# A change to a kernel

A Trainium2 kernel in raw Bass. Each change is traced through the code before it is run; then its result is given, and at the end why.

## The inputs

From the reference program:

~~~python
D_MODEL = 1024
BATCH = 1
SEQ = 256
DEPTH = 2
HEAD_DIM = 64
N_GROUP_HEADS = D_MODEL // (4 * HEAD_DIM)
N_SB_HEADS = N_GROUP_HEADS
N_GLA_HEADS = N_GROUP_HEADS
N_DIL_HEADS = N_GROUP_HEADS
N_FOX_HEADS = N_GROUP_HEADS
N_MIX_HEADS = N_SB_HEADS + N_GLA_HEADS + N_DIL_HEADS + N_FOX_HEADS
GLA_KEY_DIM = HEAD_DIM // 2
GLA_GATE_RANK = 16
GLA_GATE_TAU = 16.0
GLA_CHUNK = 16
DIL_PAIRS = ((128, 1), (512, 4), (2048, 16))
DIL_BLOCK = 128
Q_BLOCK = 128
PEER_HEADS = 8
PEER_N_KEYS = 128
PEER_N_EXPERTS = PEER_N_KEYS * PEER_N_KEYS
PEER_QUERY_DIM = 256
PEER_TOPK = 16
PEER_TOKEN_BLOCK = 128
NORM_EPS = 1e-6
GROUP_W = N_GROUP_HEADS * HEAD_DIM
GLA_QK_W = N_GLA_HEADS * GLA_KEY_DIM
IN_SPLITS = (GROUP_W, GROUP_W, GROUP_W,
             GLA_QK_W, GLA_QK_W, GROUP_W, GROUP_W, GLA_GATE_RANK,
             GROUP_W, GROUP_W, GROUP_W,
             GROUP_W, GROUP_W, GROUP_W, N_FOX_HEADS)
PROJ_W = sum(IN_SPLITS)
_drawn_inputs = setup_inputs
def setup_inputs(seed: int = 0) -> dict:
    key = jax.random.key(seed)
    ks = jax.random.split(key, 14)
    f32 = jnp.float32
    x = jax.random.normal(ks[0], (BATCH, SEQ, D_MODEL), f32)
    norm_mix_g = 1.0 + 0.02 * jax.random.normal(ks[1], (DEPTH, D_MODEL), f32)
    w_in = jax.random.normal(ks[2], (DEPTH, D_MODEL, PROJ_W), f32) * D_MODEL ** -0.5
    w_gla_up = jax.random.normal(ks[3], (DEPTH, GLA_GATE_RANK, GLA_QK_W), f32) * GLA_GATE_RANK ** -0.5
    b_gla = 0.1 * jax.random.normal(ks[4], (DEPTH, GLA_QK_W), f32)
    b_fox = 3.0 + 0.1 * jax.random.normal(ks[5], (DEPTH, N_FOX_HEADS), f32)
    head_norm_g = 1.0 + 0.02 * jax.random.normal(ks[6], (DEPTH, N_MIX_HEADS, HEAD_DIM), f32)
    w_out = jax.random.normal(ks[7], (DEPTH, N_MIX_HEADS * HEAD_DIM, D_MODEL), f32) * (N_MIX_HEADS * HEAD_DIM) ** -0.5
    norm_ffn_g = 1.0 + 0.02 * jax.random.normal(ks[8], (DEPTH, D_MODEL), f32)
    w_peer_q = jax.random.normal(ks[9], (DEPTH, D_MODEL, PEER_HEADS * PEER_QUERY_DIM), f32) * D_MODEL ** -0.5
    peer_sub_keys = jax.random.normal(ks[10], (DEPTH, PEER_HEADS, 2, PEER_N_KEYS, PEER_QUERY_DIM // 2), f32) * (PEER_QUERY_DIM // 2) ** -0.5
    peer_u = jax.random.normal(ks[11], (DEPTH, PEER_N_EXPERTS, D_MODEL), f32) * D_MODEL ** -0.5
    peer_v = 0.25 * jax.random.normal(ks[12], (DEPTH, PEER_N_EXPERTS, D_MODEL), f32)
    norm_final_g = 1.0 + 0.02 * jax.random.normal(ks[13], (D_MODEL,), f32)
    return {'x': x, 'norm_mix_g': norm_mix_g, 'w_in': w_in, 'w_gla_up': w_gla_up, 'b_gla': b_gla,
            'b_fox': b_fox, 'head_norm_g': head_norm_g, 'w_out': w_out, 'norm_ffn_g': norm_ffn_g,
            'w_peer_q': w_peer_q, 'peer_sub_keys': peer_sub_keys, 'peer_u': peer_u, 'peer_v': peer_v,
            'norm_final_g': norm_final_g}
def setup_inputs(seed=0):
    import zlib
    import numpy as np
    out = dict(_drawn_inputs(seed))
    spreads = {}
    factors = {'b_gla': 3.005, 'norm_ffn_g': 2.881, 'norm_final_g': 2.754}
    for name, (base, spread) in spreads.items():
        noise = np.random.default_rng([zlib.crc32(name.encode()), seed]).standard_normal(out[name].shape)
        drawn = base * np.exp(spread * noise) if base else spread * noise
        out[name] = jnp.asarray(drawn.astype(out[name].dtype))
    for name, factor in factors.items():
        out[name] = (out[name] * factor).astype(out[name].dtype)
    return out
~~~

## The kernel

This version passes the check below. Parts that the changes do not touch are left out, as marked.

~~~python
from contextlib import ExitStack
import numpy as np
import concourse.bass as bass
from concourse import mybir
ALU = mybir.AluOpType
ACT = mybir.ActivationFunctionType
AX = mybir.AxisListType
F32 = mybir.dt.float32
BF16 = mybir.dt.bfloat16
F32R = mybir.dt.float32r
U32 = mybir.dt.uint32
P = 128
T = 256
NTB = T // P
D = 1024
KT = D // P
DEPTH = 2
EPS = 1e-6
HD = 64
HV = HD + 1
NH = 16
GH = 4
DK = 32
CH = 32
NCH = T // CH
TAU = 16.0
RANK = 16
FOX0 = 32
SMALL = FOX0 + GH
HEADS = 8
TOPK = 16
NK = 128
HK = HEADS * TOPK
NEG = -1e30
LOWEST = -3.0e38
SLOTS = 4
CF = 1024
C_IN, C_OUT, C_PQ = 24, 8, 16
IN_T = 14
EARLY = 36
LATE = NK - EARLY
M_OUT, M_PQ, M_EARLY = C_IN, C_IN + C_OUT, C_IN + C_OUT + C_PQ
M_DENSE = M_EARLY + EARLY
M_FIRST = M_DENSE + EARLY
M_STEP = M_FIRST + 1
CARDS = M_EARLY + 2 * NK
SPLITS = CARDS - EARLY
assert CARDS % SLOTS == 0 and EARLY % SLOTS == 0 and M_EARLY % SLOTS == 0
STEP_PAIRS = (LATE - 2) // 2
SIDE = {}
_at = 0
for _name, _n in (("subk", 2 * HEADS * NK), ("small", KT * SMALL), ("up", P), ("b_gla", 1), ("b_fox", 1),
                  ("g_mix", KT), ("g_head", KT), ("g_ffn", KT)):
    SIDE[_name] = (_at, _at + _n)
    _at += _n
SIDE_F = _at
MC = {}
# ... lines 58 to 62 left out
MC_F = _at
KQ = 3 * P
CHOFF = [sum(CH * (c + 1) for c in range(n)) for n in range(NCH + 1)]
GROUPS = T // 4
# ... lines 67 to 70 left out
    def put(name, a):
        s, e = MC[name]
        mc[:a.shape[0], s:e] = a.reshape(a.shape[0], -1)
# ... lines 74 to 91 left out
def build(nc, x_in, stream, side_in, mixc_in, fixed_in, gfin_in, out):
    with ExitStack() as ctx:
        def sb(name, cols, dt=F32):
            return ctx.enter_context(nc.sbuf_tensor(name, [P, cols], dt))
        def sem(name):
            return ctx.enter_context(nc.semaphore(name))
        X = sb("X", NTB * D)[:].rearrange("p (b d) -> p b d", b=NTB)
        HTH = sb("HTH", KT * T, F32R)[:].rearrange("p (k t) -> p k t", k=KT)
        HTL = sb("HTL", KT * T, F32R)[:].rearrange("p (k t) -> p k t", k=KT)
        REG = sb("REG", NK * T)
        RING = sb("RING", SLOTS * CF)[:].rearrange("p (s c) -> p s c", s=SLOTS)
        CH_ = sb("CARD_HIGH", SLOTS * CF, F32R)[:].rearrange("p (s c) -> p s c", s=SLOTS)
        CL_ = sb("CARD_LOW", SLOTS * CF, F32R)[:].rearrange("p (s c) -> p s c", s=SLOTS)
        WH = sb("WH", 2 * T, F32R)[:].rearrange("p (b t) -> p b t", b=2)
        WL = sb("WL", 2 * T, F32R)[:].rearrange("p (b t) -> p b t", b=2)
        SIDEB = sb("SIDEB", SIDE_F)
        FIX = sb("FIX", 2 * P)
        ROUTE = sb("ROUTE", 2 * T, BF16)[:].rearrange("p (a t) -> p a t", a=2)
        GATE = sb("GATE", T)
        IOTA4 = sb("IOTA4", 4 * NK, BF16)[:].rearrange("p (n t) -> p n t", t=4)
        OHB = [sb(f"OHB{n}", 8 * NK, BF16)[:].rearrange("p (a n t) -> p a n t", a=2, t=4) for n in range(2)]
        TINY = sb("TINY", 260)
        psum = ctx.enter_context(nc.psum_tensor("psum", [P, 8, 512], F32))
        ident = FIX[:, 0:P]
        iota = FIX[:, P:2 * P]
        def side(name):
            s, e = SIDE[name]
            return SIDEB[:, s:e]
        subk = side("subk").rearrange("p (c n) -> p c n", n=NK)
        wsmall = side("small").rearrange("p (k c) -> p k c", k=KT)
        at = [0]
        top = [NK * T - 2 * KT * T]
        def reg(n):
            at[0] += n
            assert at[0] <= top[0]
            return REG[:, at[0] - n:at[0]]
        mixc = reg(MC_F)
        def mc(name):
            s, e = MC[name]
            return mixc[:, s:e]
        XN = REG[:, NK * T - NTB * D:].rearrange("p (b d) -> p b d", b=NTB)
        HT = REG[:, NK * T - 2 * NTB * D:NK * T - NTB * D].rearrange("p (k t) -> p k t", k=KT)
        GFIN = REG[:, 0:D]
        QK = reg(14 * T).rearrange("p (c t) -> p c t", t=T)
        AQ, AK, BQ, BK, CQ, CK, DQ, DKEY = 0, 2, 4, 5, 6, 8, 10, 12
        VN = reg(NTB * NH * HV).rearrange("p (b h v) -> p b h v", b=NTB, h=NH)
        RN = reg(NTB * T).rearrange("p (b c) -> p b c", b=NTB)
        SIG = reg(NTB * T).rearrange("p (b c) -> p b c", b=NTB)
        GDT = reg(T)
        GLY, GLA_A, GLC, GLQ = reg(T), reg(T), reg(T), reg(T)
        FOXY, FOXA, FOXC = reg(T), reg(T), reg(T)
        KDEC = reg(CHOFF[NCH])
        PT = [reg(GH * KQ).rearrange("p (h c) -> p h c", h=GH) for _ in range(4)]
        scores_at = at[0]
        SA, SB_, SC, SD = [reg(GH * KQ).rearrange("p (h c) -> p h c", h=GH) for _ in range(4)]
        OALL = reg(NTB * NH * HV).rearrange("p (b h v) -> p b h v", b=NTB, h=NH)
        OSQ = REG[:, scores_at:scores_at + NTB * D].rearrange("p (b h v) -> p b h v", b=NTB, h=NH)
        OT = REG[:, scores_at + 2 * GH * KQ:scores_at + 2 * GH * KQ + KT * T].rearrange("p (k t) -> p k t", k=KT)
        ONRM = XN
        at[0], top[0] = EARLY * T, NK * T
        QRY = reg(2 * HEADS * T).rearrange("p (c t) -> p c t", t=T)
        SCO = reg(NTB * 2 * HEADS * NK).rearrange("p (b c n) -> p b c n", b=NTB, n=NK)
        SCO2 = reg(2 * HEADS * NK).rearrange("p (c n) -> p c n", n=NK)
        CAND = reg(HEADS * 256).rearrange("p (h n) -> p h n", h=HEADS)
        CAND2 = reg(HEADS * 256).rearrange("p (h n) -> p h n", h=HEADS)
        PICK = reg(HEADS * 256).rearrange("p (h k a) -> p h k a", h=HEADS, k=TOPK)
        PICK2 = reg(HEADS * 256).rearrange("p (h k a) -> p h k a", h=HEADS, k=TOPK)
        TOPV = reg(2 * HK).rearrange("p (c k) -> p c k", k=TOPK)
        TOPI = reg(2 * HK).bitcast(U32).rearrange("p (c k) -> p c k", k=TOPK)
        TOPF = reg(2 * HK).rearrange("p (h c k) -> p h c k", c=2, k=TOPK)
        BEST = reg(HK).rearrange("p (h k) -> p h k", k=TOPK)
        POS = reg(HK).bitcast(U32).rearrange("p (h k) -> p h k", k=TOPK)
        POSA = reg(2 * HK).bitcast(U32).rearrange("p (c h k) -> p c h k", c=2, k=TOPK)
        POSF = reg(2 * HK).rearrange("p (c h k) -> p c h k", c=2, k=TOPK)
        CHOSEN = reg(NTB * 3 * HK).rearrange("p (b a c) -> p b a c", b=NTB, a=3)
        GSH = reg(NTB * HK).rearrange("p (b h k) -> p b h k", b=NTB, k=TOPK)
        G = REG[:, :].rearrange("p (j t) -> p j t", t=T)
        XF = X.rearrange("p b d -> p (b d)")
        OH = [t.rearrange("p (a t n) -> p a t n", a=2, t=4)
              for t in (XF[:, 0:D], XF[:, D:], SIDEB[:, 0:D], SIDEB[:, D:2 * D])]
        GEL = XF[:, 0:2 * T].rearrange("p (b t) -> p b t", b=2)
        SUMSQ, VAR, RS0, RT1 = TINY[:, 0:2], TINY[:, 2:4], TINY[:, 4:6], TINY[:, 6:8]
        RSTD = TINY[:, 8:10]
        RMID, NRMID = TINY[:, 16:16 + NCH], TINY[:, 24:24 + NCH]
        MAXN = TINY[:, 32:48].rearrange("p (g b h) -> p g b h", g=2, b=NTB)
        RDEN = TINY[:, 48:64].rearrange("p (b h) -> p b h", b=NTB)
        HSS, HVAR, HR0, HR1, HRS = [TINY[:, 64 + 32 * n:96 + 32 * n] for n in range(5)]
        GSUM = TINY[:, 224:240].rearrange("p (b h) -> p b h", b=NTB)
        GREC = TINY[:, 240:256].rearrange("p (b h) -> p b h", b=NTB)
        card_loaded = [sem(f"card_loaded{n}") for n in range(SLOTS)]
        high_ready = sem("high_ready")
        split_ready = sem("split_ready")
        card_used = sem("card_used")
        early_read = sem("early_read")
# ... lines 186 to 254 left out
        onehot_j = sem("onehot_j")
        early_low = sem("early_low")
        gate_copied = sem("gate_copied")
        gate_done = sem("gate_done")
# ... lines 259 to 266 left out
        def _(sp):
            def load(l, first, r, slot):
                sp.dma_start(RING[:, slot, :], stream[l * CARDS + first + r * SLOTS + slot])\
                    .then_inc(card_loaded[slot], 16)
            with sp.Fori(0, DEPTH) as l:
                with sp.Fori(0, M_EARLY // SLOTS + 1) as r:
                    for slot in range(SLOTS):
                        sp.wait_ge(split_ready, l * SPLITS + r * SLOTS + slot + 1)
                        load(l, 0, r, slot)
                with sp.Fori(0, EARLY // SLOTS) as r:
                    for slot in range(SLOTS):
                        sp.wait_ge(early_low, l * EARLY + r * SLOTS + slot + 1)
                        load(l, M_EARLY + SLOTS, r, slot)
                with sp.Fori(0, (CARDS - M_DENSE - SLOTS) // SLOTS) as r:
                    for slot in range(SLOTS):
                        sp.wait_ge(split_ready, l * SPLITS + SLOTS + M_EARLY + r * SLOTS + slot + 1)
                        load(l, M_DENSE + SLOTS, r, slot)
            sp.wait_ge(y_ready, 1)
            sp.dma_start(out.rearrange("a (b p) d -> p (a b) d", p=P), XN).then_inc(stored, 16)
            sp.wait_ge(stored, 16)
        @block.gpsimd
        def _(pool):
            with pool.Fori(0, DEPTH) as l:
                with pool.Fori(0, EARLY // SLOTS) as r:
                    for s in range(SLOTS):
                        pool.wait_ge(high_ready, l * CARDS + M_EARLY + r * SLOTS + s + 1)
                        pool.tensor_tensor(CL_[:, s, :], RING[:, s, :], CH_[:, s, :].bitcast(F32),
                                           ALU.subtract).then_inc(early_low, 1)
                with pool.Fori(0, GROUPS // 4) as r:
                    for s in range(4):
                        pool.wait_ge(onehot_equal, l * GROUPS + r * 4 + s + 1)
                        gates = GATE[:, bass.ds(r * 16 + s * 4, 4)].unsqueeze(2).to_broadcast([P, 4, NK])
                        pool.tensor_tensor(OH[s][:, 0], OHB[s % 2][:, 0].rearrange("p n t -> p t n"), gates,
                                           ALU.mult).then_inc(onehot_i, 1)
        @block.scalar
        def _(act):
            def rough_rsqrt(dst, tmp, src):
                act.activation(tmp, src, ACT.Ln)
                act.drain()
                return act.activation(dst, tmp, ACT.Exp, scale=-0.5)
            def norm_stats(n):
                for b in range(NTB):
                    last = act.activation(XN[:, b, :], X[:, b, :], ACT.Square, accum_out=SUMSQ[:, b:b + 1])
                last.then_inc(sumsq_done, 1)
                act.wait_ge(var_ready, n + 1)
                rough_rsqrt(RS0, RT1, VAR).then_inc(rstd_rough, 1)
            def softplus_tail(dst, src):
                act.activation(dst, src, ACT.Abs)
                act.drain()
                act.activation(dst, dst, ACT.Exp, scale=-1.0)
                act.drain()
                return act.activation(dst, dst, ACT.Ln, bias=1.0)
            def high(l, m, r=0):
                act.wait_ge(card_loaded[m % SLOTS], l * (16 * CARDS // SLOTS) + 16 * (m // SLOTS) + 16 * r + 16)
                if m >= SLOTS:
                    act.wait_ge(card_used, l * CARDS + m - SLOTS + 1 + SLOTS * r)
                act.copy(CH_[:, m % SLOTS, :], RING[:, m % SLOTS, :]).then_inc(high_ready, 1)
            act.dma_start(X, x_in.rearrange("a (b p) d -> p (a b) d", p=P)).then_inc(x_new, 16)
            act.dma_start(FIX[:, :], fixed_in).then_inc(start_loaded, 16)
            act.wait_ge(start_loaded, 16)
            with act.Fori(0, DEPTH) as l:
# ... lines 328 to 337 left out
                for c in range(C_IN):
                    high(l, c + 3)
                    if c == 4:
# ... lines 341 to 343 left out
                        softplus_tail(FOXA[FOX0:SMALL, :], FOXY[FOX0:SMALL, :]).then_inc(foxs_ready, 1)
                    act.wait_ge(card_used, l * CARDS + c + 1)
                    if c < IN_T:
                        act.activation(QK[:, c, :], psum[:, c % 4, 0:T], ACT.Copy,
                                       scale=0.125 if c in (0, 1, 6, 7, 10, 11) else 1.0).then_inc(proj_read, 1)
                    elif c % 2:
                        if c == IN_T + 1:
                            act.wait_ge(b_zeroed, l + 1)
                        p = (c - IN_T) // 2
                        for b in range(NTB):
                            src = psum[:, 4 + 2 * (p % 2) + b, 0:T]
                            if p < 4:
                                last = act.copy(VN[:, b, GH * p:GH * p + GH, 0:HD],
                                                src.rearrange("p (h v) -> p h v", h=GH))
                            else:
                                last = act.copy(RN[:, b, :], src)
                        last.then_inc(proj_read, 1)
# ... lines 361 to 370 left out
                for b in range(NTB):
                    for h in range(GH):
                        cols = slice(0, P) if b == 0 else slice(P, KQ)
                        last = act.activation(SC[:, h, cols], SC[:, h, cols], ACT.Exp, bias=MAXN[:, 0, b, h:h + 1])
                last.then_inc(c_exp, 1)
# ... lines 376 to 382 left out
                for b in range(NTB):
                    for h in range(GH):
                        cols = slice(0, P) if b == 0 else slice(P, KQ)
                        last = act.activation(SD[:, h, cols], SD[:, h, cols], ACT.Exp, bias=MAXN[:, 1, b, h:h + 1])
                last.then_inc(d_exp, 1)
                act.wait_ge(d_flip, l + 1)
                act.copy(PT[3][:, :, :], psum[:, GH:2 * GH, 0:KQ]).then_inc(pt_ready, 1)
                act.wait_ge(o_scaled, l + 1)
                act.activation(OSQ[:, :, :, :], OALL[:, :, :, 0:HD], ACT.Square).then_inc(o_sq, 1)
                act.wait_ge(hvar_ready, l + 1)
                rough_rsqrt(HR0, HR1, HVAR).then_inc(hrstd_rough, 1)
                act.wait_ge(ot_ready, l * 4 + 4)
                act.copy(HTH, OT).then_inc(o_high, 1)
                for u in range(C_OUT):
                    high(l, M_OUT + u + 3)
                act.wait_ge(card_used, l * CARDS + M_PQ)
                for n in range(4):
                    last = act.copy(X[:, n // 2, (n % 2) * 512:(n % 2 + 1) * 512], psum[:, n, :])
                last.then_inc(x_mixed, 1)
                act.drain()
                norm_stats(l * 2 + 1)
                act.wait_ge(ht_ready, l * 8 + 8)
                act.copy(HTH, HT).then_inc(h_high, 1)
                for c in range(C_PQ):
                    high(l, M_PQ + c + 3)
                    act.wait_ge(card_used, l * CARDS + M_PQ + c + 1)
                    act.copy(QRY[:, c, :], psum[:, c % 4, 0:T]).then_inc(pq_read, 1)
                for b in range(NTB):
                    for n in range(2):
                        act.wait_ge(score_done, l * 2 * NTB + 2 * b + n + 1)
                        act.copy(SCO[:, b, 8 * n:8 * n + 8, :], psum[:, 4 + 2 * n:6 + 2 * n, :]
                                 .rearrange("p b (c n) -> p (b c) n", n=NK)).then_inc(score_read, 1)
                with act.Fori(0, EARLY // 4) as r:
                    for s in range(4):
                        high(l, M_EARLY + 3 + s, r)
                        act.wait_ge(card_used, l * CARDS + M_EARLY + r * 4 + s + 1)
                        act.activation(G[:, bass.ds(r * 4 + s, 1), :], psum[:, 4 + s % 2, 0:T].unsqueeze(1),
                                       ACT.Gelu).then_inc(early_read, 1)
                act.wait_ge(gate_shift, l + 1)
                act.activation(GSH[:, :, :, :], GSH[:, :, :, :], ACT.Exp).then_inc(gate_exp, 1)
                def onehot_j_rows(r, s):
                    act.wait_ge(onehot_equal, l * GROUPS + r * 4 + s + 1)
                    act.copy(OH[s % 4][:, 1], OHB[s % 2][:, 1].rearrange("p n t -> p t n")).then_inc(onehot_j, 1)
                def late_gates(r, s):
                    act.wait_ge(gate_done, l * GROUPS + r * 4 + s + 1)
                    act.copy(G[:, EARLY:, bass.ds(r * 16 + s * 4, 4)],
                             psum[:, 4 + s, :].rearrange("p (t j) -> p j t", t=4)[:, EARLY:, :])\
                        .then_inc(gate_copied, 1)
                onehot_j_rows(0, 0)
                onehot_j_rows(0, 1)
                with act.Fori(0, GROUPS // 4 - 1) as r:
                    for s in range(4):
                        onehot_j_rows(r, s + 2)
                        late_gates(r, s)
                for s in range(4):
                    if s < 2:
                        onehot_j_rows(GROUPS // 4 - 1, s + 2)
                    late_gates(GROUPS // 4 - 1, s)
                with act.Fori(0, EARLY // 4) as r:
                    for s in range(4):
                        high(l, M_DENSE + 3 + s, r)
                def gelu_late(n, used, a):
                    act.wait_ge(card_used, l * CARDS + used)
                    act.wait_ge(wt_ready, l * NK + EARLY + n - 1)
                    act.activation(GEL[:, a, :], psum[:, 4 + a, 0:T], ACT.Gelu).then_inc(gelu_ready, 1)
                gelu_late(0, M_FIRST + 1, 0)
                with act.Fori(0, STEP_PAIRS) as r:
                    for s in range(2):
                        high(l, M_STEP + 2 + 2 * s, r)
                        high(l, M_STEP + 3 + 2 * s, r)
                        gelu_late(r * 2 + s + 1, M_STEP + 1 + 2 * s + r * 4, (s + 1) % 2)
                high(l, CARDS - 1)
                gelu_late(LATE - 1, CARDS - 2, 1)
                act.wait_ge(card_used, l * CARDS + CARDS)
                for n in range(4):
                    act.copy(X[:, n // 2, (n % 2) * 512:(n % 2 + 1) * 512], psum[:, n, :]).then_inc(x_new, 1)
                act.drain()
            act.dma_start(GFIN, gfin_in).then_inc(gfin_loaded, 16)
            norm_stats(DEPTH * 2)
        @block.vector
        def _(dve):
            def refine_rsqrt(dst, tmp, rough, var):
                dve.tensor_tensor(tmp, rough, rough, ALU.mult)
                dve.drain()
                dve.tensor_tensor(tmp, tmp, var, ALU.mult)
                dve.drain()
                dve.tensor_scalar(tmp, tmp, -0.5, 1.5, ALU.mult, ALU.add)
                dve.drain()
                dve.tensor_tensor(dst, rough, tmp, ALU.mult)
                dve.drain()
            def norm_rstd(n):
                dve.wait_ge(sumsq_done, n + 1)
                dve.tensor_scalar(VAR, SUMSQ, 1.0 / D, EPS, ALU.mult, ALU.add).then_inc(var_ready, 1)
                dve.wait_ge(rstd_rough, n + 1)
                refine_rsqrt(RSTD, RT1, RS0, VAR)
            def low(l, m, r=0):
                dve.wait_ge(high_ready, l * CARDS + m + 1 + SLOTS * r)
                dve.tensor_tensor(CL_[:, m % SLOTS, :], RING[:, m % SLOTS, :], CH_[:, m % SLOTS, :].bitcast(F32),
                                  ALU.subtract).then_inc(split_ready, 1)
            def scaled_transpose(dst, done, n, gain):
                for m in range(4):
                    dve.wait_ge(done, n * 4 + m + 1)
                    half = m % 2
                    last = dve.tensor_tensor(dst[:, 4 * half:4 * half + 4, (m // 2) * P:(m // 2 + 1) * P],
                                             psum[:, m, :].rearrange("p (k t) -> p k t", k=4),
                                             gain[:, 4 * half:4 * half + 4].unsqueeze(2).to_broadcast([P, 4, P]),
                                             ALU.mult)
                    if done is xt_done:
                        last.then_inc(ht_ready, 1)
                    else:
                        last.then_inc(ot_ready, 1)
            def norm(n, gain):
                norm_rstd(n)
                for b in range(NTB):
                    dve.tensor_scalar(XN[:, b, :], X[:, b, :], RSTD[:, b:b + 1], None, ALU.mult).then_inc(xn_ready, 1)
                scaled_transpose(HT, xt_done, n, gain)
            def norm_low(n):
                dve.wait_ge(h_high, n + 1)
                dve.tensor_tensor(HTL, HT, HTH.bitcast(F32), ALU.subtract).then_inc(h_low, 1)
            def diagonal(t):
                return t.rearrange("p h (b q) -> p h b q", b=3)[:, :, 0:3:2, :]
            def masked(t, src, name):
                m = mc(name).unsqueeze(1).to_broadcast([P, 2, P]).unsqueeze(1).to_broadcast([P, GH, 2, P])
                return dve.tensor_tensor(diagonal(t), diagonal(src), m, ALU.mult)
            def row_max(src, g):
                dve.tensor_reduce(MAXN[:, g, 0, :], src[:, :, 0:P], AX.X, ALU.max)
                dve.tensor_reduce(MAXN[:, g, 1, :], src[:, :, P:KQ], AX.X, ALU.max)
                dve.drain()
                return dve.tensor_scalar(MAXN[:, g, :, :], MAXN[:, g, :, :], -1.0, None, ALU.mult)
            def take_o(l, g, bank, order):
                dve.wait_ge(pv_done, l * 4 + order)
                for b in range(NTB):
                    last = dve.tensor_copy(OALL[:, b, GH * g:GH * g + GH, :],
                                           psum[:, bank + b, 0:GH * HV].rearrange("p (h v) -> p h v", h=GH))
                last.then_inc(o_ready, 1)
            dve.memset(TINY[:, 256:260], 0.0).then_inc(split_ready, SLOTS)
            dve.wait_ge(start_loaded, 16)
            dve.tensor_copy(IOTA4, iota.unsqueeze(2).to_broadcast([P, NK, 4]))
            with dve.Fori(0, DEPTH) as l:
                dve.wait_ge(x_new, l * 4 + 16)
# ... lines 523 to 527 left out
                for m in range(3):
                    low(l, m)
                norm_low(l * 2)
                low(l, 3)
                dve.wait_ge(small_done, l + 1)
                dve.tensor_scalar(FOXY[FOX0:SMALL, :], psum[FOX0:SMALL, 7, 0:T],
# ... lines 534 to 536 left out
                for m in range(4, 8):
                    low(l, m)
                dve.wait_ge(gls_ready, l + 1)
                dve.scalar_tensor_tensor(GLA_A, GLY, 0.0, GLA_A, ALU.max, ALU.add)
# ... lines 541 to 553 left out
                for m in range(8, C_IN + 3):
                    low(l, m)
                dve.wait_ge(r_exp, l + 1)
                dve.tensor_scalar(SIG[:, :, :], SIG[:, :, :], 1.0, None, ALU.add)
# ... lines 558 to 628 left out
                for u in range(C_OUT):
                    low(l, M_OUT + u + 3)
                norm(l * 2 + 1, side("g_ffn"))
                norm_low(l * 2 + 1)
                for m in range(M_PQ + 3, M_EARLY):
                    low(l, m)
                for b in range(NTB):
                    dve.wait_ge(score_read, l * 2 * NTB + 2 * b + 2)
# ... lines 637 to 648 left out
                        dve.max_index(TOPI[:, c, 8:16], TOPV[:, c, 8:16], SCO2[:, c, :])
                    v = TOPV.rearrange("p (h c) k -> p h c k", c=2)
                    dve.tensor_tensor(CAND.rearrange("p h (a b) -> p h a b", a=TOPK),
                                      v[:, :, 0, :].unsqueeze(3).to_broadcast([P, HEADS, TOPK, TOPK]),
                                      v[:, :, 1, :].unsqueeze(2).to_broadcast([P, HEADS, TOPK, TOPK]), ALU.add)
                    dve.drain()
                    dve.tensor_copy(TOPF, TOPI.rearrange("p (h c) k -> p h c k", c=2))
                    for h in range(HEADS):
                        dve.max(BEST[:, h, 0:8], CAND[:, h, :])
                    dve.drain()
                    for h in range(HEADS):
                        dve.max_index(POS[:, h, 0:8], BEST[:, h, 0:8], CAND[:, h, :])
                        dve.match_replace(CAND2[:, h, :], BEST[:, h, 0:8], CAND[:, h, :], LOWEST)
                    dve.drain()
                    for h in range(HEADS):
                        dve.max(BEST[:, h, 8:16], CAND2[:, h, :])
                    dve.drain()
                    for h in range(HEADS):
                        dve.max_index(POS[:, h, 8:16], BEST[:, h, 8:16], CAND2[:, h, :])
                    last = dve.tensor_tensor(GSH[:, b], BEST, BEST[:, :, 0:1].to_broadcast([P, HEADS, TOPK]),
                                             ALU.subtract)
                    if b == NTB - 1:
                        last.then_inc(gate_shift, 1)
                    dve.drain()
                    dve.tensor_scalar(POSA[:, 0], POS, 4, None, ALU.logical_shift_right)
                    dve.tensor_scalar(POSA[:, 1], POS, TOPK - 1, None, ALU.bitwise_and)
                    dve.drain()
                    dve.tensor_copy(POSF, POSA)
                    dve.drain()
                    small_iota = iota[:, 0:TOPK].unsqueeze(1).to_broadcast([P, TOPK, TOPK]).unsqueeze(1)\
                        .to_broadcast([P, HEADS, TOPK, TOPK])
                    for c, pick in ((0, PICK), (1, PICK2)):
                        dve.tensor_tensor(pick, POSF[:, c].unsqueeze(3).to_broadcast([P, HEADS, TOPK, TOPK]),
                                          small_iota, ALU.is_equal)
                    dve.drain()
                    for c, pick in ((0, PICK), (1, PICK2)):
                        dve.tensor_tensor(pick, pick, TOPF[:, :, c, :].unsqueeze(2)
                                          .to_broadcast([P, HEADS, TOPK, TOPK]), ALU.mult)
                    dve.drain()
                    for c, pick in ((0, PICK), (1, PICK2)):
                        dve.tensor_reduce(CHOSEN[:, b, c, :].rearrange("p (h k) -> p h k", h=HEADS), pick, AX.X, ALU.add)
                dve.wait_ge(gate_exp, l + 1)
                dve.tensor_reduce(GSUM, GSH, AX.X, ALU.add)
                dve.drain()
                dve.reciprocal(GREC, GSUM)
                dve.drain()
                dve.tensor_tensor(CHOSEN[:, :, 2, :].rearrange("p b (h k) -> p b h k", h=HEADS), GSH,
                                  GREC.unsqueeze(3).to_broadcast([P, NTB, HEADS, TOPK]), ALU.mult).then_inc(chosen_ready, 1)
                for m in range(3):
                    low(l, M_DENSE + m)
                for b in range(NTB):
                    dve.wait_ge(route_done, l * NTB + b + 1)
                    src = psum[:, 6 + b, 0:3 * P].rearrange("p (a t) -> p a t", a=3)
                    dve.tensor_copy(ROUTE[:, :, b * P:(b + 1) * P], src[:, 0:2, :])
                    last = dve.tensor_copy(GATE[:, b * P:(b + 1) * P], src[:, 2, :])
                last.then_inc(route_ready, 1)
                dve.drain()
                def onehot_rows(r, s, first=False):
                    if not first:
                        dve.wait_ge(onehot_i, l * GROUPS + r * 4 + s - 1)
                        dve.wait_ge(onehot_j, l * GROUPS + r * 4 + s - 1)
                    tok = ROUTE[:, :, bass.ds(r * 16 + s * 4, 4)].unsqueeze(2).to_broadcast([P, 2, NK, 4])
                    dve.tensor_tensor(OHB[s % 2], IOTA4.unsqueeze(1).to_broadcast([P, 2, NK, 4]), tok,
                                      ALU.is_equal).then_inc(onehot_equal, 1)
                def early_weights(r, s):
                    dve.wait_ge(gate_copied, l * GROUPS + r * 4 + s + 1)
                    cols = G[:, 0:EARLY, bass.ds(r * 16 + s * 4, 4)]
                    dve.tensor_tensor(cols, psum[:, 4 + s, :].rearrange("p (t j) -> p j t", t=4)[:, 0:EARLY, :],
                                      cols, ALU.mult).then_inc(gate_read, 1)
                dve.wait_ge(resid_in, l + 1)
                onehot_rows(0, 0, True)
                onehot_rows(0, 1, True)
                with dve.Fori(0, GROUPS // 4 - 1) as r:
                    for s in range(4):
                        onehot_rows(r, s + 2)
                        early_weights(r, s)
                for s in range(4):
                    if s < 2:
                        onehot_rows(GROUPS // 4 - 1, s + 2)
                    early_weights(GROUPS // 4 - 1, s)
                dve.drain()
                def weigh(col, a, used, gelu):
                    wj = G[:, bass.ds(col, 1), :]
                    if gelu is not None:
                        dve.wait_ge(gelu_ready, l * LATE + gelu)
                        dve.tensor_tensor(wj, GEL[:, a, :].unsqueeze(1), wj, ALU.mult)
                        dve.drain()
                    dve.wait_ge(card_used, l * CARDS + used)
                    dve.tensor_scalar(WH[:, a, :].unsqueeze(1), wj, 1.0, None, ALU.mult)
                    dve.drain()
                    dve.tensor_tensor(WL[:, a, :].unsqueeze(1), wj, WH[:, a, :].bitcast(F32).unsqueeze(1),
                                      ALU.subtract).then_inc(wt_ready, 1)
                with dve.Fori(0, EARLY // 4) as r:
                    for s in range(4):
                        low(l, M_DENSE + 3 + s, r)
                        weigh(r * 4 + s, s % 2, M_DENSE + s - 1 + r * 4, None)
                weigh(EARLY, 0, M_FIRST - 1, 1)
                with dve.Fori(0, STEP_PAIRS) as r:
                    for s in range(2):
                        low(l, M_STEP + 2 + 2 * s, r)
                        low(l, M_STEP + 3 + 2 * s, r)
                        weigh(r * 2 + EARLY + s + 1, (s + 1) % 2, M_STEP + 2 * s + r * 4, r * 2 + s + 2)
                low(l, CARDS - 1)
                weigh(NK - 1, 1, CARDS - 3, LATE)
            norm_rstd(DEPTH * 2)
            dve.wait_ge(gfin_loaded, 16)
            for b in range(NTB):
                last = dve.scalar_tensor_tensor(XN[:, b, :], X[:, b, :], RSTD[:, b:b + 1], GFIN, ALU.mult, ALU.mult)
            last.then_inc(y_ready, 1)
        @block.tensor
        def _(pe):
            def card(l, m, r=0):
                if M_EARLY <= m < M_DENSE:
                    pe.wait_ge(early_low, l * EARLY + m - M_EARLY + 1 + SLOTS * r)
                else:
                    split = m if m < M_EARLY else m - EARLY
                    pe.wait_ge(split_ready, SLOTS + l * SPLITS + split + 1 + SLOTS * r)
                return CH_[:, m % SLOTS, :], CL_[:, m % SLOTS, :]
            def product(out, wh, wl, xh, xl, start, stop):
                pe.matmul(out, wh, xh, start=start, stop=False)
                pe.matmul(out, wh, xl, start=False, stop=False)
                return pe.matmul(out, wl, xh, start=False, stop=stop)
            def flip_norm(n):
                for m in range(4):
                    if m % 2 == 0:
                        pe.wait_ge(xn_ready, n * 2 + m // 2 + 1)
                    for k in range(4):
                        last = pe.transpose(psum[:, m, k * P:(k + 1) * P],
                                            XN[:, m // 2, (4 * (m % 2) + k) * P:(4 * (m % 2) + k + 1) * P], ident)
                    last.then_inc(xt_done, 1)
            def columns_first(l, m, bank, r=0):
                wh, wl = [w.rearrange("p (k c) -> p k c", k=KT) for w in card(l, m, r)]
                for k in range(KT):
                    last = product(psum[:, bank, 0:T], wh[:, k, :], wl[:, k, :], HTH[:, k, :], HTL[:, k, :],
                                   k == 0, k == KT - 1)
                last.then_inc(card_used, 1)
            def pv(g, bank):
                for b in range(NTB):
                    for h in range(GH):
                        o = psum[:, bank + b, h * HV:(h + 1) * HV]
                        if b == 0:
                            last = pe.matmul(o, PT[g][:, h, 0:P], VN[:, 0, GH * g + h, :], start=True, stop=True)
                        else:
                            pe.matmul(o, PT[g][:, h, P:2 * P], VN[:, 0, GH * g + h, :], start=True, stop=False)
                            last = pe.matmul(o, PT[g][:, h, 2 * P:KQ], VN[:, 1, GH * g + h, :], start=False, stop=True)
                last.then_inc(pv_done, 1)
            def qk_scores(q, k, bank):
                for h in range(GH):
                    rows = slice(HD * (h % 2), HD * (h % 2) + HD)
                    qT, kT = QK[rows, q + h // 2, :], QK[rows, k + h // 2, :]
                    pe.matmul(psum[:, bank + h, 0:P], qT[:, 0:P], kT[:, 0:P], start=True, stop=True)
                    last = pe.matmul(psum[:, bank + h, P:KQ], qT[:, P:T], kT[:, 0:T], start=True, stop=True)
                return last
            def flip(src, bank):
                for h in range(GH):
                    for n in range(3):
                        last = pe.transpose(psum[:, bank + h, n * P:(n + 1) * P], src[:, h, n * P:(n + 1) * P], ident)
                return last
            pe.wait_ge(start_loaded, 16)
            with pe.Fori(0, DEPTH) as l:
                pe.wait_ge(side_loaded, l * 16 + 16)
                flip_norm(l * 2)
                pe.wait_ge(ht_ready, l * 8 + 4)
                for k in range(KT):
                    last = pe.matmul(psum[0:SMALL, 7, 0:T], wsmall[:, k, :], HT[:, k, :], start=(k == 0), stop=(k == KT - 1))
                last.then_inc(small_done, 1)
                pe.wait_ge(h_low, l * 2 + 1)
                for c in range(C_IN):
# ... lines 817 to 819 left out
                    if c < IN_T:
                        if c >= 4:
                            pe.wait_ge(proj_read, l * (IN_T + 5) + c - 3)
                        columns_first(l, c, c % 4)
                    else:
                        p, half = (c - IN_T) // 2, (c - IN_T) % 2
                        if half == 0 and p < 2:
# ... lines 827 to 863 left out
                for h in range(GH):
                    rows = slice(DK * h, DK * h + DK)
                    for c in reversed(range(NCH)):
                        for kb in range(c // 4 + 1):
                            m = P if kb < c // 4 else CH * (c % 4 + 1)
                            col = CH * c if kb == 0 else T + CH * (c - 4)
                            last = pe.matmul(psum[0:m, h, col:col + CH],
                                             KDEC[rows, CHOFF[c] + kb * P:CHOFF[c] + kb * P + m],
# ... lines 872 to 891 left out
                def rows_first(m, ah, al, stop, r=0):
                    ch, cl = card(l, m, r)
                    for n in range(4):
                        tb, half = slice((n // 2) * P, (n // 2 + 1) * P), slice((n % 2) * 512, (n % 2 + 1) * 512)
                        last = product(psum[:, n, :], ah[:, tb], al[:, tb], ch[:, half], cl[:, half], False, stop)
                    last.then_inc(card_used, 1)
# ... lines 898 to 908 left out
                for b in range(NTB):
                    if b:
                        pe.wait_ge(score_read, l * 2 * NTB + 2 * b)
                    for c in range(2 * HEADS):
                        last = pe.matmul(psum[:, 4 + c // 4, (c % 4) * NK:(c % 4 + 1) * NK],
                                         QRY[:, c, b * P:(b + 1) * P], subk[:, c, :], start=True, stop=True)
                        if c % 8 == 7:
                            last.then_inc(score_done, 1)
                pe.wait_ge(score_read, l * 2 * NTB + 2 * NTB)
                def early_columns(r, first):
                    for s in range(4):
                        if s >= 2 or not first:
                            pe.wait_ge(early_read, l * EARLY + r * 4 + s - 1)
                        columns_first(l, M_EARLY + s, 4 + s % 2, r)
                early_columns(0, True)
                with pe.Fori(1, EARLY // 4) as r:
                    early_columns(r, False)
                pe.wait_ge(chosen_ready, l + 1)
# ... lines 927 to 936 left out
                def gate_groups(r, first):
                    for s in range(4):
                        pe.wait_ge(onehot_i, l * GROUPS + r * 4 + s + 1)
                        pe.wait_ge(onehot_j, l * GROUPS + r * 4 + s + 1)
                        if not first:
                            pe.wait_ge(gate_read, l * GROUPS + r * 4 + s - 3)
                        for t in range(4):
                            last = pe.matmul(psum[:, 4 + s, t * NK:(t + 1) * NK], OH[s][:, 0, t, :], OH[s][:, 1, t, :],
                                             start=True, stop=True)
                        last.then_inc(gate_done, 1)
                gate_groups(0, True)
                with pe.Fori(1, GROUPS // 4) as r:
                    gate_groups(r, False)
                with pe.Fori(0, EARLY // 4) as r:
                    for s in range(4):
                        pe.wait_ge(wt_ready, l * NK + r * 4 + s + 1)
                        rows_first(M_DENSE + s, WH[:, s % 2, :], WL[:, s % 2, :], False, r)
                columns_first(l, M_FIRST, 4)
                def step(r, s, stop):
                    columns_first(l, M_STEP + 2 * s, 4 + (s + 1) % 2, r)
                    pe.wait_ge(wt_ready, l * NK + EARLY + r * 2 + s + 1)
                    rows_first(M_STEP + 1 + 2 * s, WH[:, s % 2, :], WL[:, s % 2, :], stop, r)
                with pe.Fori(0, STEP_PAIRS) as r:
                    for s in range(2):
                        step(r, s, False)
                step(STEP_PAIRS, 0, False)
                pe.wait_ge(wt_ready, (l + 1) * NK)
                rows_first(CARDS - 1, WH[:, 1, :], WL[:, 1, :], True)
def kernel(x, norm_mix_g, w_in, w_gla_up, b_gla, b_fox, head_norm_g, w_out, norm_ffn_g,
           w_peer_q, peer_sub_keys, peer_u, peer_v, norm_final_g):
# ... lines 967 to 971 left out
    def columns(w):
        return w.reshape(KT, P, -1, P).transpose(2, 1, 0, 3).reshape(-1, P, CF)
    def halves(w):
        return w.reshape(2, KT // 2, P, -1, 256).transpose(3, 0, 2, 1, 4).reshape(-1, P, CF)
# ... lines 976 to 978 left out
    by_column, by_token = [0, 1, 3, 4, 8, 9, 11, 12], [2, 5, 10, 13, 6]
    u_at = np.array([M_EARLY + j for j in range(EARLY)] + [M_FIRST + 2 * n - (n > 0) for n in range(LATE)])
    v_at = np.array([M_DENSE + j for j in range(EARLY)] + [M_STEP + 1 + 2 * n for n in range(LATE - 1)] + [CARDS - 1])
    stream = np.empty((DEPTH, CARDS, P, CF), f32)
    sides = np.zeros((DEPTH, P, SIDE_F), f32)
    for l in range(DEPTH):
        stream[l, 0:IN_T] = columns(np.concatenate([w_in[l][:, part[n]] for n in by_column], 1))
        stream[l, IN_T:C_IN] = halves(np.concatenate([w_in[l][:, part[n]] for n in by_token], 1))
        stream[l, M_OUT:M_PQ] = w_out[l].reshape(C_OUT, P, CF)
        stream[l, M_PQ:M_EARLY] = columns(w_peer_q[l])
        stream[l, u_at] = peer_u[l].reshape(P, NK, KT, P).transpose(1, 3, 2, 0).reshape(NK, P, CF)
        stream[l, v_at] = peer_v[l].reshape(P, NK, D).transpose(1, 0, 2)
        def put(name, a):
            s, e = SIDE[name]
            sides[l, :a.shape[0], s:e] = a.reshape(a.shape[0], -1)
# ... lines 994 to 1005 left out
    arrays = {
        "x_in": np.ascontiguousarray(x),
        "stream": stream.reshape(DEPTH * CARDS, P, CF),
        "side": sides,
        "mixc": mixc,
# ... lines 1011 to 1014 left out
    aps = [nc.dram_tensor(n, a.shape, F32, kind="ExternalInput").ap() for n, a in arrays.items()]
    y = nc.dram_tensor("y", (1, T, D), F32, kind="ExternalOutput").ap()
# ... lines 1017 to 1020 left out
~~~

## The check

Each version is built for the chip and then run in the instruction-level simulator with its race detector on. The run must end, and the outputs must be finite and agree with the reference within bounds. A version can fail by a data race, a semaphore race, a deadlock, NaN or inf, wrong values, a read of memory that it has not written, or a refusal by the build. The simulator fills memory that was never written with NaN and refuses most reads of bytes that still belong to an earlier tile. The race detector takes semaphore waits and drains, with what follows from them, as order. Queue order serves between TensorE's matmuls and transposes, except in the row-tile case below; on another engine it does not order a compute instruction's write after an earlier compute instruction's read, whatever the distance. It also counts as data races, when nothing orders them, two engines on one PSUM bank and 32-partition quadrant, reads included; two matmuls from different row tiles of one tiling mode into one bank and quadrant; and two Pool instructions in which different Q7 cores both read or both write the same 16 partitions, the cores being counted from each operand's start partition. A wait on an engine's compute instruction covers its earlier compute instructions. Most reads of SBUF or PSUM bytes last written under another tensor's name are refused, padding included.

## Change 1, to the kernel above

~~~diff
--- before.py
+++ after.py
@@ -428,16 +428,16 @@
                     act.copy(G[:, EARLY:, bass.ds(r * 16 + s * 4, 4)],
                              psum[:, 4 + s, :].rearrange("p (t j) -> p j t", t=4)[:, EARLY:, :])\
                         .then_inc(gate_copied, 1)
-                onehot_j_rows(0, 0)
-                onehot_j_rows(0, 1)
+                for s in range(3):
+                    onehot_j_rows(0, s)
                 with act.Fori(0, GROUPS // 4 - 1) as r:
                     for s in range(4):
-                        onehot_j_rows(r, s + 2)
                         late_gates(r, s)
+                        onehot_j_rows(r, s + 3)
                 for s in range(4):
-                    if s < 2:
-                        onehot_j_rows(GROUPS // 4 - 1, s + 2)
                     late_gates(GROUPS // 4 - 1, s)
+                    if s < 1:
+                        onehot_j_rows(GROUPS // 4 - 1, s + 3)
                 with act.Fori(0, EARLY // 4) as r:
                     for s in range(4):
                         high(l, M_DENSE + 3 + s, r)
@@ -694,7 +694,7 @@
                 dve.drain()
                 dve.tensor_tensor(CHOSEN[:, :, 2, :].rearrange("p b (h k) -> p b h k", h=HEADS), GSH,
                                   GREC.unsqueeze(3).to_broadcast([P, NTB, HEADS, TOPK]), ALU.mult).then_inc(chosen_ready, 1)
-                for m in range(3):
+                for m in range(2):
                     low(l, M_DENSE + m)
                 for b in range(NTB):
                     dve.wait_ge(route_done, l * NTB + b + 1)
@@ -718,13 +718,14 @@
                 dve.wait_ge(resid_in, l + 1)
                 onehot_rows(0, 0, True)
                 onehot_rows(0, 1, True)
+                onehot_rows(0, 2)
                 with dve.Fori(0, GROUPS // 4 - 1) as r:
                     for s in range(4):
-                        onehot_rows(r, s + 2)
+                        onehot_rows(r, s + 3)
                         early_weights(r, s)
                 for s in range(4):
-                    if s < 2:
-                        onehot_rows(GROUPS // 4 - 1, s + 2)
+                    if s < 1:
+                        onehot_rows(GROUPS // 4 - 1, s + 3)
                     early_weights(GROUPS // 4 - 1, s)
                 dve.drain()
                 def weigh(col, a, used, gelu):
@@ -740,16 +741,17 @@
                                       ALU.subtract).then_inc(wt_ready, 1)
                 with dve.Fori(0, EARLY // 4) as r:
                     for s in range(4):
-                        low(l, M_DENSE + 3 + s, r)
                         weigh(r * 4 + s, s % 2, M_DENSE + s - 1 + r * 4, None)
+                        low(l, M_DENSE + 2 + s, r)
+                low(l, M_STEP + 1)
                 weigh(EARLY, 0, M_FIRST - 1, 1)
                 with dve.Fori(0, STEP_PAIRS) as r:
                     for s in range(2):
                         low(l, M_STEP + 2 + 2 * s, r)
                         low(l, M_STEP + 3 + 2 * s, r)
                         weigh(r * 2 + EARLY + s + 1, (s + 1) % 2, M_STEP + 2 * s + r * 4, r * 2 + s + 2)
-                low(l, CARDS - 1)
-                weigh(NK - 1, 1, CARDS - 3, LATE)
+                low(l, SPLITS - 1)
+                weigh(NK - 1, 1, SPLITS - 3, LATE)
             norm_rstd(DEPTH * 2)
             dve.wait_ge(gfin_loaded, 16)
             for b in range(NTB):
@@ -758,11 +760,7 @@
         @block.tensor
         def _(pe):
             def card(l, m, r=0):
-                if M_EARLY <= m < M_DENSE:
-                    pe.wait_ge(early_low, l * EARLY + m - M_EARLY + 1 + SLOTS * r)
-                else:
-                    split = m if m < M_EARLY else m - EARLY
-                    pe.wait_ge(split_ready, SLOTS + l * SPLITS + split + 1 + SLOTS * r)
+                pe.wait_ge(split_ready, SLOTS + l * SPLITS + m + 1 + SLOTS * r)
                 return CH_[:, m % SLOTS, :], CL_[:, m % SLOTS, :]
             def product(out, wh, wl, xh, xl, start, stop):
                 pe.matmul(out, wh, xh, start=start, stop=False)
~~~

### Trace

1. The hunks, in diff order.
- ACT one-hot section: three `onehot_j_rows` before the loop instead of two; inside, `late_gates(r, s)` precedes `onehot_j_rows(r, s + 3)`; the tail issues one more. It touches OH, OHB, G, PSUM banks 4 to 7, `onehot_j`, `gate_copied`.
- DVE after `chosen_ready`: `low` for two dense cards instead of three (CL_, `split_ready`).
- DVE one-hot section: rows are built three groups ahead (OHB, `onehot_equal`).
- DVE dense loop: `low(l, M_DENSE + 2 + s, r)` after `weigh`, then `low(l, M_STEP + 1)`; the ending uses `SPLITS - 1` and `SPLITS - 3` in place of `CARDS - 1` and `CARDS - 3`.
- PE `card`: one wait, `split_ready >= SLOTS + l * SPLITS + m + 1 + SLOTS * r`, for every card; the `early_low` wait goes.

2. Constants. EARLY = 36, LATE = 92, M_EARLY = 24 + 8 + 16 = 48, M_DENSE = 84, M_FIRST = 120, M_STEP = 121, CARDS = 304, SPLITS = 268, GROUPS = 64, STEP_PAIRS = 45.

3. ACT and DVE one-hot rotation. Group g goes into OHB[g % 2]. `onehot_rows(r, s + 3)` builds g = 4r+s+3 and waits `onehot_i` and `onehot_j` at g - 1, so group g-2, the last reader of that half, is done. First trip: g = 2 waits 1 and 1; g = 3 waits 2 and 2. ACT supplies j for groups 0, 1, 2 before its first `late_gates`, and Pool supplies i as each `onehot_equal` arrives. Then `early_weights(0, 0)` waits `gate_copied` 1, which ACT gives from `late_gates(0, 0)`. Nothing circular arises there. Middle trip, r = 7, s = 1: g = 32 waits 31 and 31, and ACT issues j for group 31 after `late_gates` of group 28; PE needs only groups up to 28 for that. Last: the loops end at g = 62 with r = 14, s = 3, and the tail adds g = 63. All 64 groups are covered.

4. Can OH[g % 4] be overwritten while PE reads group g-4? Pool waits only on `onehot_equal` g+1. In DVE order `onehot_rows` for g follows `early_weights` for g-4, whose wait `gate_copied >= g - 3` rests on ACT's wait `gate_done >= g - 3`, so PE has finished g-4. For ACT's own half, `late_gates` of g-3 comes before j of g. Both writers are ordered after the reads.

5. Dense `low` order. Old: cards 84 to 86, then 87 to 122. New: 84, 85, then 86 to 121, then `low(l, M_STEP + 1)` = 122. The same cards in the same sequence. `weigh` for k = 2 waits `card_used` 84 + 2 - 1 = 85, which needs only card 84 multiplied; its split exists. Taken by itself, the move starves nobody.

6. The new `card`. How many `split_ready` increments exist when PE asks for early card 48? Layer 0: the memset gives SLOTS = 4. The printed `low` calls cover 0-2, 3, 4-7, 8-26 (`range(8, C_IN + 3)`), 27-34 (`M_OUT + u + 3`) and 35-47 (`range(M_PQ + 3, M_EARLY)`): 48 cards. The total is 52.
Could an unprinted line add more? In the full layer, 48 before the early cards plus 3 + 36 + 180 + 1 = 220 from card 84 on make 268 = SPLITS in the passing code. SP's and PE's exact counts over layers use that stride, so there is no spare `low` hidden in the left-out DVE lines.

7. What does PE wait for? `early_columns(0, True)`, s = 0, calls `columns_first(l, M_EARLY + s, 4 + s % 2, r)`, so `card(0, 48, 0)` waits `split_ready >= 4 + 0 + 48 + 1 = 53`. The count is 52. The split of card 48 is made by Pool: `pool.tensor_tensor(CL_[:, s, :], ...).then_inc(early_low, 1)`, which raises `early_low` and never `split_ready`. Pool will complete card 48 once `high_ready` reaches 49, yet PE no longer looks at `early_low`.

8. Who can bring the 53rd? Next in DVE order is `low(l, M_DENSE + 0)`, placed after `dve.wait_ge(gate_exp, l + 1)`. That `low` also waits `high_ready >= 85`. ACT raises `gate_exp` only after its early loop `with act.Fori(0, EARLY // 4) as r`, whose first trip runs `high(l, 51, 0)` and then `act.wait_ge(card_used, 0 + 48 + 0 + 0 + 1)`, which is 49. `card_used` stands at 48, since PE raises it once per finished card and card 48 has not started.
The ring is: PE waits `split_ready` 53 from DVE; DVE waits `gate_exp` 1 from ACT; ACT waits `card_used` 49 from PE. No value is supplied by Pool or SP: Pool goes on splitting cards 48 to 51 and then waits for `high_ready` 53; SP refills until `early_low` stops. The ring holds whatever the timings are.

9. Does DVE get as far as that wait? Its score loop needs `score_read`, which ACT gives after PE's `score_done`; PE issues all scores before `early_columns`. DVE therefore finishes the top-16 work, raises `gate_shift`, and stops at `gate_exp`. That matches step 8.

10. Remaining places, briefly. `low(l, SPLITS - 1)` is card 267, slot 3, as 303 is; it waits `high_ready >= l*304 + 268` instead of `+ 304`, so the read of CH_ slot 3 would not be ordered after the high copy of card 303. `weigh(NK - 1, 1, SPLITS - 3, LATE)` waits `card_used` 265 instead of 301, a lax guard on WH and WL. For cards from 84 on, PE also asks for 36 more splits than have been counted: card 84 wants 89, while its own split is number 53 by count. All of this lies beyond the stop in layer 0.

11. Is something before the stop already a race? Up to PE's card 48, all changed waits are unchanged in value, because for m < 48 the old `split` equalled m. The one-hot and dense edits lie after it. No earlier fault has a place to occur.

12. Forecast. The possible races at the layer's end are never reached. The ring of step 8 is met first, in layer 0 at the first early card, and is certain on every schedule: the run should stop with PE, DVE and ACT waiting on each other.

Verdict before the run: it deadlocks (chance of passing: 2 in 100).

### Result

The version deadlocked.

~~~text
DeadlockException: Deadlock detected!
simulate(): machine quiescent with 42 timeline(s) still parked — deadlock:
  core 0 I-1903: parked on SemWait { wait: SyncWait { sync_type: semaphore, id: 171, ant_name: Some("gate_exp"), wait_mode: sem_ge_reg, wait_value: None, wait_reg: Some("DVE_tmp_1265") }, receive_overhead_ns: 7 }
  core 0 I-256: parked on SemWait { wait: SyncWait { sync_type: semaphore, id: 104, ant_name: Some("high_ready"), wait_mode: sem_ge_reg, wait_value: None, wait_reg: Some("Pool_tmp_253") }, receive_overhead_ns: 35 }
  core 0 I-3880: parked on SemWait { wait: SyncWait { sync_type: semaphore, id: 105, ant_name: Some("split_ready"), wait_mode: sem_ge_reg, wait_value: None, wait_reg: Some("PE_tmp_3877") }, receive_overhead_ns: 29 }
[cut]
~~~

## Trying a fix

Steps 7 and 8 found it: `DVE_tmp_1265` belongs to `gate_exp`, `PE_tmp_3877` to `split_ready`; `Pool_tmp_253` on `high_ready` is fallout. `card` must again consult `early_low` and subtract EARLY later. Step 10's `SPLITS - 1` and `SPLITS - 3` confuse counts with cards, so both return.

~~~diff
--- before.py
+++ after.py
@@ -751,6 +751,6 @@
                         low(l, M_STEP + 3 + 2 * s, r)
                         weigh(r * 2 + EARLY + s + 1, (s + 1) % 2, M_STEP + 2 * s + r * 4, r * 2 + s + 2)
-                low(l, SPLITS - 1)
-                weigh(NK - 1, 1, SPLITS - 3, LATE)
+                low(l, CARDS - 1)
+                weigh(NK - 1, 1, CARDS - 3, LATE)
             norm_rstd(DEPTH * 2)
             dve.wait_ge(gfin_loaded, 16)
@@ -761,5 +761,9 @@
         def _(pe):
             def card(l, m, r=0):
-                pe.wait_ge(split_ready, SLOTS + l * SPLITS + m + 1 + SLOTS * r)
+                if M_EARLY <= m < M_DENSE:
+                    pe.wait_ge(early_low, l * EARLY + m - M_EARLY + 1 + SLOTS * r)
+                else:
+                    split = m if m < M_EARLY else m - EARLY
+                    pe.wait_ge(split_ready, SLOTS + l * SPLITS + split + 1 + SLOTS * r)
                 return CH_[:, m % SLOTS, :], CL_[:, m % SLOTS, :]
             def product(out, wh, wl, xh, xl, start, stop):
~~~

Card 48 now waits for `early_low` 1 from Pool, and card 84 for `split_ready` 53, its own split. The ending waits for `high_ready` 304 and `card_used` 301. The three-ahead rotation still orders OHB by g - 1 and OH by group g - 4. Dense card k + 86 is split after weight k, two cards before PE needs it. The remaining risk is an ordering in left-out lines, which looks small. Chance of passing: 93 in 100.

The patched version passed the check.

The pass shows that the patched version neither stops at card 48 nor trips a check later in either layer; it was not run on a chip. The patch cures the fault and gives up the single wait in `card`. The rotation and dense order stay. Raising `split_ready` from Pool too would mix two engines' counts and need SP's waits recounted. The restored ending numbers were not tested alone.

## Why change 1 failed

The deciding rule comes from the code: a wait must be reachable from increments that do not themselves depend on it. Before the change, `if M_EARLY <= m < M_DENSE:` sent PE to the semaphore that Pool raises for those cards, and `m - EARLY` kept the later waits in step with DVE's own splits. A chip would hang too, since the Trainium skill's page "Debugging Trainium Hangs" lists unsatisfiable semaphore waits as a cause (not run).

The trace in hindsight. The forecast was right. Steps 6 to 8 decided it, and they hold. Step 6 argued past left-out lines from 48 + 220 = 268, and the result agrees with it. The result shows PE, DVE and Pool parked as steps 7 to 9 say; ACT's wait is not printed.

Step 10's further places, the ending waits of 268 for 304 and 265 for 301 and the 36 surplus splits asked from card 84 on, were not reached; the patched version has none of them. Step 10 missed that the wait of 265 leaves no hole: `weigh` first waits for `gelu_ready` at `LATE`, which ACT raises only after `gelu_late(LATE - 1, CARDS - 2, 1)` has waited for `card_used` 302, so WH and WL stay guarded. The wait of 268 has no such cover, since no other wait in front of that `low` orders it after the high copy of card 303. Its pass also supports steps 3 to 5, since the one-hot and dense reordering stands in it unchanged.

To carry over. When a change merges waits on two producers' semaphores into one, count for the first card of each range what the remaining semaphore has received, and check that its next increment does not depend on that wait.
